# A change to a kernel

A Trainium2 kernel in raw Bass. Each change is traced through the code before it is run; then its result is given, and at the end why.

## The inputs

From the reference program:

~~~python
D_MODEL = 1024
BATCH = 1
SEQ = 256
DEPTH = 1
DEC_BATCH = 8
DEC_SEQ = 1
PAST_LEN = 1024
PAGE_SIZE = 128
HEAD_DIM = 64
A_HEADS = 8
A_WIDTH = A_HEADS * HEAD_DIM
A_DECAY_RANK = 64
A_ICLR_RANK = 64
A_GATE_RANK = 128
A_GN_EPS = 64e-5
B_HEADS = 8
B_KV_HEADS = 2
B_GROUP = B_HEADS // B_KV_HEADS
B_WIDTH = B_HEADS * HEAD_DIM
KV_WIDTH = B_KV_HEADS * HEAD_DIM
CMP_BLOCK = 32
CMP_HIDDEN = 128
SEL_BLOCK = 64
SEL_RATIO = SEL_BLOCK // CMP_BLOCK
TOP_N = 16
WINDOW = 512
Q_BLOCK = 128
FORCE_SCORE = 1e4
N_BUCKETS = 32
MAX_EXACT = N_BUCKETS // 2
MAX_DISTANCE = 1024
N_EXPERTS = 32
TOP_K = 4
D_FF = 1024
SWIGLU_ALPHA = 1.702
SWIGLU_LIMIT = 7.0
MOE_CHUNK = 128
NORM_EPS = 1e-6
NEG_INF = -1e30
A_COLS = (A_WIDTH, A_WIDTH, A_WIDTH, A_DECAY_RANK, A_ICLR_RANK, A_GATE_RANK)
A_PROJ = 3 * A_WIDTH + A_DECAY_RANK + A_ICLR_RANK + A_GATE_RANK
B_PROJ = B_WIDTH + 6 * KV_WIDTH + 3 * B_HEADS
GATE_PROJ = 2 * D_MODEL
MIX_COLS = (A_PROJ, B_PROJ, GATE_PROJ)
~~~

The reference program's inputs, by name, type and shape:

~~~text
x_prompt: float32 [1, 256, 1024]
x_sample: float32 [8, 1, 1024]
cache_cmp_kv: float32 [1, 80, 128, 2, 2, 64]
cache_sel_kv: float32 [1, 80, 128, 2, 2, 64]
state_win_kv: float32 [1, 8, 512, 2, 2, 64]
state_rwkv: float32 [1, 8, 8, 64, 64]
state_rwkv_shift: float32 [1, 8, 1792]
page_table: int32 [8, 8]
norm_attn: float32 [1, 1024]
w_in: float32 [1, 1024, 5144]
mu_shift: float32 [1, 1792]
w0: float32 [1, 512]
w_decay_up: float32 [1, 64, 512]
a0: float32 [1, 512]
w_iclr_up: float32 [1, 64, 512]
w_gate_up: float32 [1, 128, 512]
k_k: float32 [1, 512]
k_a: float32 [1, 512]
r_k: float32 [1, 8, 64]
ln_x_w: float32 [1, 512]
ln_x_b: float32 [1, 512]
pe_cmp_k: float32 [1, 32, 64]
pe_cmp_v: float32 [1, 32, 64]
w_cmp_k1: float32 [1, 2048, 128]
w_cmp_k2: float32 [1, 128, 64]
w_cmp_v1: float32 [1, 2048, 128]
w_cmp_v2: float32 [1, 128, 64]
rel_bias: float32 [32, 8]
w_br_a: float32 [1, 512, 1024]
w_br_b: float32 [1, 512, 1024]
w_out: float32 [1, 1024, 1024]
norm_ffn: float32 [1, 1024]
w_router: float32 [1, 1024, 32]
b_router: float32 [1, 32]
w_up: float32 [1, 32, 1024, 2048]
b_up: float32 [1, 32, 2048]
w_down: float32 [1, 32, 1024, 1024]
b_down: float32 [1, 32, 1024]
norm_final: float32 [1024]
~~~

## The kernel

This version passes the check below. Parts that the changes do not touch are left out, as marked.

~~~python
import math
from contextlib import ExitStack
import numpy as np
import concourse.bass as bass
from concourse import mybir
F32 = mybir.dt.float32
BF16 = mybir.dt.bfloat16
I32 = mybir.dt.int32
U32 = mybir.dt.uint32
ALU = mybir.AluOpType
ACT = mybir.ActivationFunctionType
AX = mybir.AxisListType.X
P = 128
D = 1024
KD = D // P
TP, TS = 256, 8
T = TP + TS
TILES = [(0, P), (P, P), (TP, TS)]
HD = 64
AP_COLS = 1792
NA_T = AP_COLS // P
QT, KVT, GT, MT = 14, 18, 24, 25
NT = 41
CH = 64
NORM_EPS, GN_EPS = 1e-6, 64e-5
NPAGE, PAGE, NB = 8, 128, 8
PAST = NPAGE * PAGE
NEG = -1e30
SCALE = HD ** -0.5
NEXP, TOPK, FF = 32, 4, 1024
# ... lines 31 to 33 left out
SLOTS = 64
MORE = 16
NCHUNK = NEXP + MORE
PRM = {}
# ... lines 38 to 40 left out
    PRM[_n] = _r
    _r += _c
NPRM = _r
def shape_constants():
# ... lines 45 to 73 left out
    rank = np.stack([i[:, None] < i[None, :], np.ones((P, P), bool)], 1).astype(f)
    tok = (P * np.arange(3)[None, :, None] + i[:, None, None]) + np.zeros((1, 1, TOPK), int)
    dest = np.stack([2 * tok + 1, 2 * (TOPK * tok + np.arange(TOPK)) + 1], -1).astype(f)
    pick = (np.arange(NEXP)[:, None] == np.arange(NEXP + 1)[None, :]).astype(f)
    return masks, carry, hot, cmp_seen, cols, samples, numbers, rank, dest, pick
def build(nc, a, o, scratch):
    ctx = ExitStack()
    with ctx:
        stage_sems = []
        def sem(name, lasting=False):
            s = nc.alloc_semaphore(name)
            if not lasting:
                stage_sems.append(s)
            return s
        def clear_semaphores():
# ... lines 89 to 96 stand in the diff
        def stepper(eng, chain):
            def step(ins, signal=None):
                s = signal or chain
                s.n += 1
                ins.then_inc(s.sem, 1)
                eng.wait_ge(s.sem, s.n)
            return step
        act_chain, dve_chain, pool_chain = (Signal(n + "_step", lasting=True) for n in ("act", "dve", "pool"))
        psum = ctx.enter_context(nc.psum_tensor("bank", [P, 8, 512], F32))
        banks = [psum[:, i, :] for i in range(8)]
        masks = sb(ctx, "masks", [P, 3 * P + 11 * CH])
        ident, mean_m, ones_m = (masks[:, P * j:P * j + P] for j in range(3))
        id_m, low_m, up_m, upi_m, level0T_m, *level_m = (masks[:, 3 * P + CH * j:3 * P + CH * j + CH] for j in range(11))
        prm = sb(ctx, "prm", [P, NPRM])
        gain = sb(ctx, "ffn_gain", [P, D])
        R = {}
        after = P
# ... lines 114 to 118 left out
        R["in"] = sem("route_consts_in", True)
        x = sb(ctx, "x", [P, 3, D])
        top_w = sb(ctx, "top_w", [P, 3, TOPK])
        src_row = sb(ctx, "src_row", [P, NCHUNK], U32)
        slot_tw = sb(ctx, "slot_tokens", [P, NCHUNK, 2])
        over = sb(ctx, "overflow", [1, 2 * MORE], I32)
# ... lines 125 to 130 stand in the diff
        outs = Signal("outputs_written", lasting=True)
        win_copied = sem("window_copied", lasting=True)
        yaT = sb(front, "yaT", [P, 4, T])
        C = {}
        def cmp_piece(pool, p):
            src = a["cache_cmp_kv"][0].rearrange("n (q s r) a g d -> (n q s) (r a g d)", q=4, s=8)
            for t in range(2):
                pool.indirect_dma_start(C["raw"][p][:, t, :], None, src,
                                        bass.IndirectOffsetOnAxis(ap=C["idx"][:, p, t:t + 1], axis=0)).then_inc(C["raw_in"][p], 16)
# ... lines 140 to 147 left out
        def rwkv():
# ... lines 149 to 152 left out
            C["hT"] = sb(front, "hT", [P, KD, T])
# ... lines 154 to 163 left out
            with ExitStack() as st:
# ... lines 165 to 171 left out
                br = sb(st, "bt_tok_rb", [P, 16, 2, HD])
# ... lines 173 to 176 left out
        def project(ps, ar, q, wc, av, br, vt, ktt, r, k, v):
            with nc.Block() as block, ExitStack() as st:
                hT = C["hT"]
                w = sb(st, "w_group", [P, 3, KD, 256])
                rows = sb(st, "prm_rows", [NPRM, P])
                ss = sb(st, "square_sums", [P, 3])
# ... lines 183 to 202 left out
                sq, ms, root, xn_ok = sem("squares"), sem("mean_squares"), sem("roots"), sem("xn_ready")
                prmT, pv, hTp, hT_ok = sem("prm_turned"), sem("prev_turned"), sem("h_turned"), sem("h_ready")
                proj, evict = sem("proj_done"), sem("proj_evicted")
                ps_ok, lin, lora, lev = Signal("lora_shift_done"), sem("lora_in_ready"), sem("lora_done"), sem("lora_evicted")
                sq_ok, kkn = sem("kk_squares_ready"), sem("kk_sum_done")
                pre, exps, pv_read = Signal("cum_ready"), sem("exps_done"), Signal("prev_read")
                kvp, kv_ok, shp, sh_ok = sem("kv_turned"), sem("kv_ready"), sem("shift_turned"), sem("shift_ready")
                sh_out = sem("shift_stored")
                smr, smp, sm_ok, sm_st = Signal("sample_ready"), sem("sample_turned"), sem("sample_rows_ready"), sem("sample_stored")
                tin, tokp, tk_a, tk_d = Signal("tok_inputs_ready"), sem("tok_turned"), sem("tok_ready_act"), sem("tok_ready_dve")
# ... lines 213 to 217 left out
                def _(sp):
                    sp.dma_start(x[:, 0, :], a["x_prompt"][0, 0:P, :]).then_inc(x_in, 16)
                    sp.dma_start(x[:, 1, :], a["x_prompt"][0, P:TP, :]).then_inc(x_in, 16)
                    sp.dma_start(x[0:TS, 2, :], a["x_sample"][:, 0, :]).then_inc(x_in, 16)
# ... lines 222 to 233 left out
                    for b, name in enumerate(("cmp", "sel", "win")):
                        for t in range(2):
                            sp.dma_start(o[name + "_p"][0, 0, P * t:P * t + P].rearrange("t a g d -> t (a g d)"),
                                         kvtok[:, t, 256 * b:256 * b + 256]).then_inc(outs.sem, 16)
                        dst = o["win_s"][0, :, 511] if name == "win" else o[name + "_s"][0, :, 0]
                        sp.dma_start(dst.rearrange("t a g d -> t (a g d)"),
                                     kvtok[0:TS, 2, 256 * b:256 * b + 256]).then_inc(outs.sem, 16)
                    outs.n += 16 * 9
                    sp.wait_ge(sm_ok, 6)
                    sp.dma_start(scratch["rwkv_in"].rearrange("c b n -> b c n"), small_rows).then_inc(sm_st, 16)
                    sp.wait_ge(sm_st, 16)
                @block.gpsimd
                def _(pool):
                    pool.dma_start(shift_rows, a["state_rwkv_shift"][0]).then_inc(sh_in, 16)
                    for name, n in (("norm_attn", 8), ("mu_shift", 14), ("w0", 4), ("a0", 4), ("k_k", 4), ("k_a", 4), ("r_k", 4)):
                        src = a[name][0].flatten() if len(a[name].shape) > 2 else a[name][0]
                        pool.dma_start(rows[PRM[name]:PRM[name] + n, :], src.rearrange("(r c) -> r c", c=P)).then_inc(prm_in, 16)
                    pool.dma_start(carry, a["c_carry"]).then_inc(ca_in, 16)
                    pool.wait_ge(sh_ok, 4)
                    pool.dma_start(o["shift_p"][0], shift_out[0:1, :]).then_inc(sh_out, 16)
                    pool.dma_start(o["shift_s"][0], shift_out[1:9, :]).then_inc(sh_out, 16)
                    pool.wait_ge(sh_out, 32)
# ... lines 256 to 322 left out
                def _(dve):
                    step = stepper(dve, dve_chain)
                    tt_, ts_, stt = nc.vector.tensor_tensor, nc.vector.tensor_scalar, nc.vector.scalar_tensor_tensor
# ... lines 326 to 408 left out
                def _(pe):
# ... lines 410 to 441 left out
                    def lora_up(i):
                        cs = slice(P * (i % 4), P * (i % 4) + P)
# ... lines 444 to 468 left out
                    for i in range(6):
                        t0, n = TILES[i // 2]
# ... lines 471 to 501 left out
        def rwkv_chunks(ar, q, bk, wc, av, br, vt, ktt, r, v):
            with nc.Block() as block, ExitStack() as st:
                L, X, Y, AK, RK = (sb(st, "m_" + n, [P, 16, HD]) for n in ("L", "X", "Y", "AK", "RK"))
# ... lines 505 to 527 left out
                def _(sp):
                    heads = lambda t: t.rearrange("b (h d) -> (b h) d", h=8)
                    rows = lambda t, i: t.rearrange("b h i j -> (b h) (i j)")[:, half * HD * i:half * HD * (i + 1)]
                    for i in range(2):
                        ps_ = slice(n * i, n * i + n)
                        sp.dma_start(sS[ps_].rearrange("p i j -> p (i j)"), rows(a["state_rwkv"][0], i)).then_inc(s_in, 16)
                        for c, src in enumerate((0, 1, 2, 3, 5)):
                            sp.dma_start(vec[ps_, c, :], heads(scratch["rwkv_in"][src])).then_inc(s_in, 16)
                        sp.dma_start(val[ps_, :], heads(scratch["rwkv_in"][4])[:, half * i:half * i + half]).then_inc(s_in, 16)
                    cmp_weights(sp, C["w1"], 0, C["w_in"])
                    for i, n_ in enumerate("kv"):
                        sp.dma_start(C["w2"][:, i], a[f"w_cmp_{n_}2"][0]).then_inc(C["w_in"], 16)
                    sp.wait_ge(soe, 1)
                    for g, gs in enumerate(halves_of):
                        sp.dma_start(o["wkv_p"][0, 0].rearrange("(m g) i j -> g i m j", g=2)[g], out_st[gs]).then_inc(wkv_out, 16)
                @block.scalar
                def _(act):
                    copy = lambda dst, src: nc.scalar.activation(dst, src, ACT.Copy)
                    for i in range(N):
                        act.wait_ge(t1d, i + 1)
                        if i >= 2:
                            act.wait_ge(dxd, i - 1)
                        copy(T1[:, 8 * (i % 2):8 * (i % 2) + 8], blocks(i % 2)).then_inc(t1e, 1)
                        if i in (1, 2):
                            tt = i - 1
                            act.wait_ge(akd, tt + 1)
                            copy(av[:, 8 * tt:8 * tt + 8, 1, :], blocks(6 + tt)).then_inc(ake, 1)
                    act.wait_ge(wud, 1)
                    copy(wu[:, 0:8].rearrange("p b c d -> p (b c d)"), psum[:, 0:2, :].rearrange("p a b -> p (a b)")).then_inc(wu_a, 1)
                    for i in range(2):
                        act.wait_ge(nd, i + 1)
                        copy(NS[:, 8 * i:8 * i + 8], blocks(6 + i)).then_inc(ne, 1)
                    act.wait_ge(so, 1)
                    copy(out_st[:], banks[0][:, 0:256].rearrange("p (m t) -> p m t", m=4)).then_inc(soe, 1)
                    act.wait_ge(yd, 1)
                    copy(y[:, :, P:TP].rearrange("p m (c t) -> p c m t", c=2), banks[5].rearrange("p (c m t) -> p c m t", c=2, m=4))
                @block.gpsimd
                def _(pool):
                    step = stepper(pool, pool_chain)
                    tt_ = nc.gpsimd.tensor_tensor
                    pool.wait_ge(C["idx_ok"], 8)
                    cmp_piece(pool, 0)
                    for tt in range(2):
                        bs = slice(8 * tt, 8 * tt + 8)
                        wide = lambda mk: mk[:, None, :].to_broadcast([P, 8, HD])
                        pool.wait_ge(l_ok.sem, tt + 1)
                        step(tt_(X[:, bs], L[:, bs], wide(level_m[0]), ALU.mult))
                        step(tt_(X[:, bs], X[:, bs], wide(id_m), ALU.add), x_ok)
                    for c in range(1, 4):
                        step(tt_(Dg[:, 4 * c:4 * c + 4], id_m[:, None, :].to_broadcast([P, 4, HD]),
                                 wc[:, :, c:c + 1].to_broadcast([P, 4, HD]), ALU.mult), dg_ok)
# ... lines 579 to 828 left out
                    b = scratch["bias"].tensor
# ... lines 830 to 847 left out
                def _(pool):
                    for p in range(1, 8):
                        cmp_piece(pool, p)
                    step = stepper(pool, pool_chain)
                    for m in range(4):
                        pool.wait_ge(aff, m + 1)
                        step(nc.gpsimd.tensor_tensor(y[:, m, :], y[:, m, :], bonus[:, m, :], ALU.add))
                        step(nc.gpsimd.tensor_tensor(yaT[:, m, :], y[:, m, :], C["gate"][:, m, :], ALU.mult))
# ... lines 856 to 1035 left out
        def attend_prompt(sel, rows, qg, yb, B0, B1, gtok, sc_, sel_in, bin_):
            with nc.Block() as block, ExitStack() as st:
# ... lines 1038 to 1056 left out
                def _(sp):
                    sp.dma_start(cseen[:], a["c_cmp_seen"]).then_inc(cin, 16)
                    for g in range(2, NG // 2):
                        sp.wait_ge(mtd, 2 * (g - 1))
                        gate_weights(sp, g)
                    sp.dma_start(sc_["const"][:], a["c_samples"]).then_inc(sc_["in"], 16)
                    sp.dma_start(sc_["bias"], bass.AP(scratch["bias"].tensor, ZERO, [[0, 16], [NX, 8], [1, PAST + 1]])).then_inc(sc_["in"], 16)
                    sp.wait_ge(cin, 16)
                @block.gpsimd
                def _(pool):
                    step = stepper(pool, pool_chain)
                    step(nc.gpsimd.memset(pc[:], 0.0), pc_ok)
                    src = a["cache_sel_kv"][0].rearrange("n (q r) a g d -> (n q) (r a g d)", r=4)
                    step = stepper(pool, pool_chain)
                    step(nc.gpsimd.memset(sc_["Q"], 0.0), sc_["q_ok"])
                    for g, gs in enumerate(halves_of):
                        for j in range(2):
                            for r in range(4):
                                h = 8 * j + 4 * g + r
                                step(nc.gpsimd.tensor_copy(sc_["Q"][gs, 4 * j:4 * j + 4, h], qg[gs, r, TP + 4 * j:TP + 4 * j + 4]), sc_["q_ok"])
                    for s in range(NB):
                        pool.wait_ge(mtd, s + 1)
                        for c in range(2):
                            pool.indirect_dma_start(sel[:, s, c].rearrange("p r n -> p (r n)"), None, src,
                                                    bass.IndirectOffsetOnAxis(ap=rows[:, 2 * s + c:2 * s + c + 1], axis=0)).then_inc(sel_in[s], 16)
                @block.scalar
                def _(act):
# ... lines 1084 to 1091 left out
                    for i, (h, tt) in enumerate(units):
                        nk = P * (tt + 1)
                        act.wait_ge(se_, i + 1)
                        for br in range(2):
                            ins = nc.scalar.activation(s_sb[:, i % 2, br, 0:nk], s_sb[:, i % 2, br, 0:nk], ACT.Exp,
                                                       bias=mx[:, i, br:br + 1], accum_out=den[:, i, br:br + 1])
# ... lines 1098 to 1106 left out
                def _(dve):
                    step = stepper(dve, dve_chain)
                    tt_, ts_, stt = nc.vector.tensor_tensor, nc.vector.tensor_scalar, nc.vector.scalar_tensor_tensor
# ... lines 1110 to 1133 left out
                    def scores(i):
                        h, tt = units[i]
                        nk = P * (tt + 1)
                        bias = (B0, B1)[tt][:, h, ::-1][:, None, :].to_broadcast([P, 2, nk])
# ... lines 1138 to 1168 left out
                def _(pe):
# ... lines 1170 to 1240 left out
                    for i in range(16):
                        lo, n = (0, KD) if i < 8 else (KD // 2 * (i % 2), KD // 2)
# ... lines 1243 to 1248 left out
        def attend_samples(sel, qg, yb, B1, sc_, sel_in, br_in):
            with nc.Block() as block, ExitStack() as st:
                Q, bias, const, c_in = (sc_[z] for z in ("Q", "bias", "const", "in"))
# ... lines 1252 to 1256 left out
                parts = spare[:, 1281:1281 + 16 * HD].rearrange("p (a d) -> p a d", d=HD)
# ... lines 1258 to 1261 left out
                ss, sw, PTc = b1[:, 0:PAST + 1], b1[:, PAST + 1:PAST + 514], b1[:, PAST + 514:PAST + 514 + P]
# ... lines 1263 to 1267 left out
                score, pick, mn = sb(st, "blk_score", [P, 17]), sb(st, "blk_pick", [P, 17]), sb(st, "blk_min", [P, 2])
# ... lines 1269 to 1274 left out
                misc, turned, ev_a, ev_d, acc = (sem("s_" + n) for n in ("misc_scores", "k_turned", "kT_act", "kT_dve", "scores_added"))
# ... lines 1276 to 1287 left out
                def _(sp):
                    for s in range(NB):
                        sp.dma_start(win[s].rearrange("p c n -> p (c n)"),
                                     a["state_win_kv"][0, s].rearrange("(p c) a g d -> p (c a g d)", p=P)).then_inc(w_in, 16)
                    sp.wait_ge(turned, 16)
                    for i, n in enumerate("ab"):
                        for c in range(4):
                            sp.dma_start(sel[:, 4 * i + c, :, :, 0:P], a[f"w_br_{n}"][0][P * c:P * c + P, :].rearrange("p (a b n) -> p a b n", a=2, b=4)).then_inc(br_in, 16)
                    sp.wait_ge(w_in, 16 * NB)
# ... lines 1297 to 1321 left out
                def _(dve):
                    step = stepper(dve, dve_chain)
                    tt_, ts_, stt = nc.vector.tensor_tensor, nc.vector.tensor_scalar, nc.vector.scalar_tensor_tensor
# ... lines 1325 to 1357 left out
                    for c in range(2):
                        part = ss[:, 512 * c:512 * c + 512]
# ... lines 1360 to 1391 left out
                    nc.vector.reduce_sum(y[:], parts.rearrange("p a d -> p d a"), axis=AX).then_inc(y_ok, 1)
                @block.tensor
                def _(pe):
# ... lines 1395 to 1398 left out
                    mmul(banks[0][:, 2 * P:2 * P + 24], one_b, sc_["gtok"][0:TS, 2, :], start=True, stop=True).then_inc(own_d, 1)
# ... lines 1400 to 1414 left out
                    def turn(gi):
                        j, c = groups[gi]
                        for k in range(4):
# ... lines 1418 to 1431 left out
                            mm.then_inc(turned, 1)
# ... lines 1433 to 1439 left out
                    for gi in range(6):
# ... lines 1441 to 1445 left out
                        if gi == 3:
                            pe.wait_ge(cp_ok, 1)
                            mmul(banks[3][:, 128:160], group, sc[:], start=True, stop=True)
                            turned_by_product(banks[3][:, 2 * P:3 * P], sc4[:].rearrange("p a b -> p (a b)"), ident).then_inc(impd, 1)
# ... lines 1450 to 1474 left out
                    for g, gs in enumerate(halves_of):
                        mm = mmul(banks[3 + g][gs, 0:P], y[:], ident, start=True, stop=True)
                    mm.then_inc(yt, 1)
# ... lines 1478 to 1493 stand in the diff
                    for dst, src in ((gain[:], bass.AP(a["norm_ffn"].tensor, 0, [[0, P], [1, D]])),
                                     (R["br"], bass.AP(a["b_router"].tensor, 0, [[0, P], [1, NEXP]])),
                                     (R["wr"], a["w_router"][0].rearrange("(c p) n -> p c n", p=P)),
                                     (R["num"], a["c_numbers"]), (R["rk"], a["c_rank"]), (R["dest"], a["c_dest"])):
# ... lines 1498 to 1503 stand in the diff
                    pool.dma_start(o["win_s"][0, :, 0:511].rearrange("b t a g d -> b (t a g d)"),
                                   a["state_win_kv"][0, :, 1:512].rearrange("b t a g d -> b (t a g d)")).then_inc(win_copied, 16)
                @block.scalar
                def _(act):
# ... lines 1508 to 1530 stand in the diff
                    pe.wait_ge(br_in, 16 * 8)
                    for m in range(KD):
                        if m >= 2:
                            pe.wait_ge(mix_ok, m - 1)
                        for i, src in enumerate((yaT, ybT)):
# ... lines 1536 to 1557 stand in the diff
            work = sb(moe, "ex_work", [P, 8, 512])
            for name, shape, dt in (("ring", [P, 16, 2 * FF], F32), ("bias", [2 * NEXP, 3 * FF], F32), ("pick", [2 * NEXP, NEXP + 1], F32),
                                    ("pick_up", [2 * NEXP, SLOTS], F32), ("pick_down", [2 * NEXP, SLOTS], F32),
# ... lines 1561 to 1568 left out
            for n in ("up_used", "down_used", "x_in", "x_turned", "xT_ready", "up_done", "g_ready", "sig_ready", "h_ready",
                      "h_turned", "hT_ready", "down_done", "y_ready", "tw_read", "back_ready", "comb", "added", "u_read", "idx", "pick_up", "pick_down"):
                S[n] = sem("ex_" + n)
# ... lines 1572 to 1583 stand in the diff
                cnt, extra, base = sb(st, "counts", [P, NEXP]), sb(st, "extra", [P, NEXP]), sb(st, "extra_base", [P, NEXP])
                tmp = sb(st, "route_tmp", [P, NEXP])
# ... lines 1586 to 1668 stand in the diff
                    step(nc.vector.tensor_copy(rank[0:TS, 2, :], banks[5][0:TS, 64:96]))
                    step(nc.vector.tensor_copy(cnt[:], banks[5][:, 96:128]))
                    step(ts_(extra[:], cnt[:], float(SLOTS), None, ALU.is_gt))
# ... lines 1672 to 1690 left out
                    step(stt(ocol[:], first[:], -100.0, ocol[:], ALU.mult, ALU.add))
                    last = lambda ap, n: ap.unsqueeze(3).to_broadcast([P, 3, TOPK, n])
                    step(tt_(xeq[:], num[:, 0:MORE].unsqueeze(1).unsqueeze(1).to_broadcast([P, 3, TOPK, MORE]), last(ocol[:], MORE), ALU.is_equal))
# ... lines 1694 to 1699 stand in the diff
                    for t in range(3):
                        step(ts_(B["iota"][:, P * t:P * t + P], num[:, 0:P], 2.0, float(2 * P * t + 1), ALU.mult, ALU.add))
                    step(tt_(wl[:], upto[:].unsqueeze(1).to_broadcast([1, MORE, NEXP]),
# ... lines 1703 to 1706 left out
                    dve.wait_ge(tab, 1)
                    b7 = banks[6][:, 0:2 * NCHUNK].rearrange("p (a b) -> p a b", a=2)
                    step(ts_(empty[:], b7[:, 0, :], 0.0, 1e6, ALU.is_equal, ALU.mult))
                    step(stt(rows_f[:], b7[:, 0, :], num[:, 2 * P:2 * P + 1], empty[:], ALU.add, ALU.add))
                    step(nc.vector.tensor_copy(src_row[:], rows_f[:]))
                    step(nc.vector.tensor_copy(slot_tw[:].rearrange("p c j -> p j c"), b7))
# ... lines 1713 to 1732 stand in the diff
                            nu = TILES[u][1]
                            mmul(banks[5][0:n, 32 * t:32 * t + 32], rk[0:nu, 0 if u == t else 1, 0:n], asg[0:nu, u, :], start=(u == 0), stop=(u == t))
                    for u, (_, nu) in enumerate(TILES):
                        mm = mmul(banks[5][:, 96:128], rk[0:nu, 1, :], asg[0:nu, u, :], start=(u == 0), stop=(u == 2))
                    mm.then_inc(rkd, 1)
                    for i in range(12):
                        if i % TOPK == 0:
                            pe.wait_ge(cell_ok, i // TOPK + 1)
# ... lines 1741 to 1743 left out
                    mm.then_inc(tab, 1)
# ... lines 1745 to 1749 left out
        def expert_tiles(B, S):
# ... lines 1751 to 1760 left out
            ss = sb(moe, "final_ss", [P, 3])
            sq, ms, root, y_ok = (sem("fin_" + n) for n in ("squares", "ms", "root", "y_ready"))
# ... lines 1763 to 1770 left out
            with nc.Block() as block:
                @block.sync
                def _(sp):
# ... lines 1774 to 1792 left out
                    sp.dma_start(gain[:], bass.AP(a["norm_final"].tensor, 0, [[0, P], [1, D]])).then_inc(g_in, 16)
# ... lines 1794 to 1846 left out
                def _(act):
                    def turned_x(e):
                        act.wait_ge(S["x_turned"], e + 1)
                        nc.scalar.activation(B["xT"][:].rearrange("p a b -> p (a b)"), banks[6][:], ACT.Copy).then_inc(S["xT_ready"], 1)
# ... lines 1851 to 1887 left out
                    def squares(t, n):
# ... lines 1889 to 1987 left out
                def _(pe):
# ... lines 1989 to 1994 left out
                    def turn_h(e):
                        pe.wait_ge(S["h_ready"], e + 1)
                        for k in range(4):
                            mm = nc.tensor.transpose(banks[7][:, P * k:P * k + P], B["h"][:].rearrange("s (p c) -> s c p", c=4)[:, k, :], ident)
                        mm.then_inc(S["h_turned"], 1)
# ... lines 2000 to 2011 left out
                    def up(e, wait, inner=False):
# ... lines 2013 to 2017 left out
                        for n in (0, 2, 1, 3):
                            lo, es = SLOTS * (n % 2), slice(NEXP * (n // 2), NEXP * (n // 2) + NEXP)
                            mmul(banks[n // 2][lo:lo + SLOTS, :], B["pick_up"][es, :], B["bias"][es, 512 * n:512 * n + 512], start=True, stop=False)
                        pe.wait_ge(S["xT_ready"], e + 1)
                        for k in range(KD):
# ... lines 2023 to 2026 left out
                            for n in range(4):
                                lo = SLOTS * (n % 2)
# ... lines 2029 to 2033 left out
                    def down(e, pair, half, wait):
                        pe.wait_ge(S["hT_ready"], e + 1)
# ... lines 2036 to 2074 left out
                    def further(c, e, first):
# ... lines 2076 to 2081 left out
                        pe.wait_ge(xT_ready, c + 1)
                        pe.wait_ge(pick_ok, c + 1)
                        pe.wait_ge(w_in, 256 * (c + 1))
                        for n in range(4):
                            lo = SLOTS * (n % 2)
# ... lines 2087 to 2091 left out
                        pe.wait_ge(h_ready, c + 1)
                        for k in range(4):
                            mm = nc.tensor.transpose(banks[7][:, P * k:P * k + P], B["h"][:, P * k:P * k + P], ident)
                        mm.then_inc(h_turned, 1)
                        pe.wait_ge(hT_ready, c + 1)
                        for n in range(2):
                            lo = SLOTS * n
# ... lines 2099 to 2112 left out
        clear_semaphores()
        attend()
# ... lines 2115 to 2120 stand in the diff
           ("bias", (8, NX), F32), ("h", (T, D), F32)]
INS = ['x_prompt', 'x_sample', 'cache_cmp_kv', 'cache_sel_kv', 'state_win_kv', 'state_rwkv', 'state_rwkv_shift', 'page_table',
# ... lines 2123 to 2129 left out
def kernel(**inputs):
# ... lines 2131 to 2139 left out
    for name, shape in OUTS:
        o[name] = nc.dram_tensor(f"out_{name}", shape, F32, kind="ExternalOutput").ap()
    scratch = {name: nc.dram_tensor(f"scratch_{name}", shape, dt).ap() for name, shape, dt in SCRATCH}
# ... lines 2143 to 2145 left out
~~~

## The check

Each version is built for the chip and then run in the instruction-level simulator with its race detector on. The run must end, and the outputs must be finite and agree with the reference within bounds. A version can fail by a data race, a semaphore race, a deadlock, NaN or inf, wrong values, a read of memory that it has not written, or a refusal by the build. The simulator fills memory that was never written with NaN and refuses most reads of bytes that still belong to an earlier tile. The race detector takes semaphore waits and drains, with what follows from them, as order. Queue order serves between TensorE's matmuls and transposes, except in the row-tile case below; on another engine it does not order a compute instruction's write after an earlier compute instruction's read, whatever the distance. It also counts as data races, when nothing orders them, two engines on one PSUM bank and 32-partition quadrant, reads included; two matmuls from different row tiles of one tiling mode into one bank and quadrant; and two Pool instructions in which different Q7 cores both read or both write the same 16 partitions, the cores being counted from each operand's start partition. A wait on an engine's compute instruction covers its earlier compute instructions. Most reads of SBUF or PSUM bytes last written under another tensor's name are refused, padding included.

## Change 1, to the kernel above

~~~diff
--- before.py
+++ after.py
@@ -89,8 +89,8 @@
             nc.clear_and_free_semaphores(list(stage_sems))
             stage_sems.clear()
             nc.all_engine_barrier()
-        def sb(stack, name, shape, dt=F32):
-            return stack.enter_context(nc.sbuf_tensor(name, shape, dt))
+        def sb(stack, name, shape, dt=F32, side=None):
+            return stack.enter_context(nc.sbuf_tensor(name, shape, dt, side=side))
         class Signal:
             def __init__(self, name, lasting=False):
                 self.sem, self.n = sem(name, lasting), 0
@@ -125,6 +125,8 @@
         def col(name, j=0):
             return prm[:, PRM[name] + j:PRM[name] + j + 1]
         moe = ctx.enter_context(ExitStack())
+        bridge = ctx.enter_context(ExitStack())
+        M = {}
         front = ctx.enter_context(ExitStack())
         pT = sb(front, "pT", [P, NT, T])
         kvtok = sb(front, "kvtok", [P, 3, 768])
@@ -1478,16 +1480,22 @@
         def merge(sel, br_in):
             with nc.Block() as block, ExitStack() as st:
                 mix = sb(st, "mixed", [P, KD, T])
-                oT = sb(st, "outT", [P, KD, T])
+                M["xT"] = sb(bridge, "x_T", [P, KD, T], side="right")
+                M["part"] = sb(bridge, "logit_parts", [P, 2, T], side="right")
+                M["fold"] = sb(bridge, "fold", [P, 2 * NEXP], side="right")
+                xT, part, fold, wr = M["xT"], M["part"], M["fold"], R["wr"]
+                twice = kvtok[:, 0, 0:P]
+                sqT = pT[:, MT:MT + KD, :]
                 ta, tb = (C["gate"][:, 2 * i:2 * i + 2, :] for i in range(2))
-                ab, mix_ok, od, oe, td, te = (sem("mg_" + n) for n in
-                                                    ("ab", "mix_ready", "out", "outT_ready", "turned", "x_ready"))
+                ab, mix_ok, od, oe, twice_ok, wr_ok, sqd, partd, part_a, part_d, x_clear = (sem("mg_" + n) for n in (
+                    "ab", "mix_ready", "out", "xT_ready", "twice_ready", "router_scaled", "squares", "parts", "logits_read", "squares_read", "x_cleared"))
                 root_w = sb(st, "table_of_root", [P, 1])
                 wo_in, x_again = sem("mg_w_out_in"), sem("x_in_again")
                 @block.sync
                 def _(sp):
                     for c in range(KD):
                         sp.dma_start(sel[:, c, :, :, P:256], a["w_out"][0][P * c:P * c + P, :].rearrange("p (a b n) -> p a b n", a=2, b=4)).then_inc(wo_in, 16)
+                    sp.wait_ge(x_clear, 1)
                     for t, (t0, n) in enumerate(TILES):
                         src = a["x_prompt"][0, t0:t0 + n, :] if t < 2 else a["x_sample"][:, 0, :]
                         sp.dma_start(x[0:n, t, :], src).then_inc(x_again, 16)
@@ -1498,6 +1506,7 @@
                         sp.dma_start(dst, src).then_inc(R["in"], 16)
                 @block.gpsimd
                 def _(pool):
+                    nc.gpsimd.memset(x[:, 2, :], 0.0).then_inc(x_clear, 1)
                     pool.wait_ge(wo_in, 16 * KD)
                     pool.wait_ge(x_again, 48)
                     pool.wait_ge(R["in"], 16 * 6)
@@ -1508,23 +1517,31 @@
                     nc.scalar.activation(root_w[:], ident[:, 0:1], ACT.Sqrt)
                     for m in range(KD):
                         act.wait_ge(od, m + 1)
-                        nc.scalar.activation(oT[:, m, :], banks[m % 2][:, 0:T], ACT.Copy, scale=0.5).then_inc(oe, 1)
+                        nc.scalar.activation(xT[:, m, :], banks[m % 2][:, 0:T], ACT.Copy, scale=0.5).then_inc(oe, 1)
+                    act.wait_ge(partd, 1)
+                    nc.scalar.activation(part[:, 0, :], banks[2][:, 0:T], ACT.Copy).then_inc(part_a, 1)
                 @block.vector
                 def _(dve):
                     step = stepper(dve, dve_chain)
                     tt_, stt = nc.vector.tensor_tensor, nc.vector.scalar_tensor_tensor
+                    nc.vector.tensor_scalar(twice, ident, 2.0, None, ALU.mult).then_inc(twice_ok, 1)
+                    nc.vector.memset(fold[:, NEXP:2 * NEXP], 1.0 / (NEXP * D))
+                    for g in range(4):
+                        gs = slice(NEXP * g, NEXP * g + NEXP)
+                        nc.vector.tensor_copy(fold[gs, 0:NEXP], ident[gs, gs])
                     for m in range(KD):
                         dve.wait_ge(ab, m + 1)
                         step(stt(ta[:, m % 2, :], pT[:, MT + m, :], 1.0, banks[2 * (m % 2)][:, 0:T], ALU.add, ALU.mult))
                         step(stt(tb[:, m % 2, :], pT[:, MT + 8 + m, :], 1.0, banks[2 * (m % 2) + 1][:, 0:T], ALU.add, ALU.mult))
                         tt_(mix[:, m, :], ta[:, m % 2, :], tb[:, m % 2, :], ALU.add).then_inc(mix_ok, 1)
                         dve.wait_ge(mix_ok, m + 1)
-                    dve.wait_ge(x_again, 48)
-                    for i in range(6):
-                        n = TILES[i // 2][1]
-                        cs = slice(512 * (i % 2), 512 * (i % 2) + 512)
-                        dve.wait_ge(td, i + 1)
-                        tt_(x[0:n, i // 2, cs], x[0:n, i // 2, cs], banks[4 + i % 2][0:n, :], ALU.add).then_inc(te, 1)
+                    dve.wait_ge(R["in"], 16 * 6)
+                    tt_(wr[:], wr[:], prm[:, PRM["norm_ffn"]:PRM["norm_ffn"] + KD].unsqueeze(2).to_broadcast([P, KD, NEXP]), ALU.mult).then_inc(wr_ok, 1)
+                    for m in range(KD):
+                        dve.wait_ge(oe, m + 1)
+                        tt_(sqT[:, m, :], xT[:, m, :], xT[:, m, :], ALU.mult).then_inc(sqd, 1)
+                    dve.wait_ge(partd, 2)
+                    nc.vector.tensor_copy(part[:, 1, :], banks[3][:, 0:T]).then_inc(part_d, 1)
                 @block.tensor
                 def _(pe):
                     mmul = nc.tensor.matmul
@@ -1536,22 +1553,31 @@
                             for c in range(4):
                                 mm = mmul(banks[2 * (m % 2) + i][:, 0:T], sel[:, 4 * i + c, m // 4, m % 4, 0:P], src[:, c, :], start=(c == 0), stop=(c == 3))
                         mm.then_inc(ab, 1)
-                    pe.wait_ge(mix_ok, KD)
+                    pe.wait_ge(mix_ok, KD - 1)
                     pe.wait_ge(wo_in, 16 * KD)
+                    pe.wait_ge(x_again, 48)
+                    pe.wait_ge(twice_ok, 1)
                     for m in range(KD):
                         if m >= 2:
                             pe.wait_ge(oe, m - 1)
                         for c in range(KD):
-                            mm = mmul(banks[m % 2][:, 0:T], sel[:, c, m // 4, m % 4, P:256], mix[:, c, :], start=(c == 0), stop=(c == KD - 1))
+                            if m == 0 and c == KD - 1:
+                                pe.wait_ge(mix_ok, KD)
+                            mmul(banks[m % 2][:, 0:T], sel[:, c, m // 4, m % 4, P:256], mix[:, c, :], start=(c == 0), stop=False)
+                        for t, (t0, n) in enumerate(TILES):
+                            mm = mmul(banks[m % 2][:, t0:t0 + n], x[:, t, P * m:P * m + P], twice[:, 0:n], start=False, stop=(t == 2))
                         mm.then_inc(od, 1)
-                    pe.wait_ge(oe, KD)
-                    for i in range(6):
-                        t0, n = TILES[i // 2]
-                        if i >= 2:
-                            pe.wait_ge(te, i - 1)
-                        for j in range(4):
-                            mm = nc.tensor.transpose(banks[4 + i % 2][0:n, P * j:P * j + P], oT[:, 4 * (i % 2) + j, t0:t0 + n], ident)
-                        mm.then_inc(td, 1)
+                    pe.wait_ge(wr_ok, 1)
+                    for m in range(KD):
+                        gs = slice(NEXP * (m % 4), NEXP * (m % 4) + NEXP)
+                        pe.wait_ge(oe, m + 1)
+                        mm = mmul(banks[2][gs, 0:T], wr[:, m, :], xT[:, m, :], start=(m < 4), stop=(m >= 4))
+                    mm.then_inc(partd, 1)
+                    for m in range(KD):
+                        gs = slice(NEXP * (m % 4), NEXP * (m % 4) + NEXP)
+                        pe.wait_ge(sqd, m + 1)
+                        mm = mmul(banks[3][gs, 0:T], R["rk"][:, 1, 0:NEXP], sqT[:, m, :], start=(m < 4), stop=(m >= 4))
+                    mm.then_inc(partd, 1)
         B, S = {}, {}
         def expert_buffers():
             front.close()
@@ -1572,12 +1598,13 @@
         def route():
             with nc.Block() as block, ExitStack() as st:
                 h = B["rows"]
-                hT = sb(st, "h_T", [P, KD, T])
+                row_banks = [banks[i] for i in (0, 1, 2, 3, 7, 0)]
+                xT, lparts, fold = M["xT"], M["part"], M["fold"]
                 wr, br, num, rk, dest = (R[z] for z in ("wr", "br", "num", "rk", "dest"))
-                ss = sb(st, "ffn_ss", [P, 3])
+                ss, top_d = sb(st, "ffn_ss", [P, 3]), sb(st, "top_below", [P, 3, TOPK])
                 lg = sb(st, "logits", [P, 3, NEXP])
                 top, topi, topf = sb(st, "top8", [P, 3, 8]), sb(st, "top8_i", [P, 3, 8], U32), sb(st, "top8_f", [P, 3, 8])
-                nmax, tsum = sb(st, "top_nmax", [P, 3]), sb(st, "top_sum", [P, 3])
+                tsum = sb(st, "top_sum", [P, 3])
                 oh = sb(st, "one_hot", [P, 3, TOPK, NEXP])
                 asg = sb(st, "assigned", [P, 3, NEXP])
                 rank = sb(st, "rank", [P, 3, NEXP])
@@ -1586,83 +1613,83 @@
                 rki, part, slot, ocol, first = (sb(st, "rt_" + n, [P, 3, TOPK]) for n in ("rank_k", "part", "slot", "ocol", "first"))
                 cell = sb(st, "cells", [P, 3, TOPK, 2, NCHUNK])
                 ohr, xeq = sb(st, "one_hot_times", [P, 3, TOPK, NEXP]), sb(st, "extra_hit", [P, 3, TOPK, MORE])
-                hit = hT[:].rearrange("p a b -> p (a b)")[:, 0:3 * TOPK * P].rearrange("p (a b c) -> p a b c", a=3, b=TOPK)
+                hit = xT[:].rearrange("p a b -> p (a b)")[:, 0:3 * TOPK * P].rearrange("p (a b c) -> p a b c", a=3, b=TOPK)
                 rows_f = sb(st, "rows_f", [P, NCHUNK])
                 empty = sb(st, "rows_empty", [P, NCHUNK])
                 ov = sb(st, "over_f", [1, 2 * MORE])
                 wl, upto = sb(st, "over_w", [1, MORE, NEXP]), sb(st, "over_upto", [1, NEXP])
                 warm = sb(st, "table_of_exp", [P, 1])
-                b_in, top_ok = sem("ex_bias_in"), Signal("top_w_cleared")
-                ms, root, h_ok, hg_ok, hTd, hTe, lgd, st_, rkd = (sem("rt_" + n) for n in (
-                    "ms", "root", "h_ready", "hg_ready", "h_turned", "hT_ready", "logits", "stored", "ranks"))
-                sq, asg_ok, mxr, ex, cell_ok, tab, cntd = (sem("rt_" + n) for n in ("squares", "assigned_ready", "max_ready", "exp", "cells_ready", "table", "counts"))
+                b_in, ss_ok = sem("ex_bias_in"), Signal("ss_cleared")
+                ms, root, h_ok, hg_ok, td, te, lgd, st_, rkd = (sem("rt_" + n) for n in (
+                    "ms", "root", "h_scaled", "h_ready", "turned", "x_ready", "logits", "stored", "ranks"))
+                rst_ok, msd, asg_ok, mxr, ex, cell_ok, tab = (sem("rt_" + n) for n in (
+                    "rms_ready", "mean_squares", "assigned_ready", "below_ready", "exp", "cells_ready", "table"))
                 @block.sync
                 def _(sp):
-                    for i in range(2):
-                        es = slice(NEXP * i, NEXP * i + NEXP)
-                        sp.dma_start(B["bias"][es, 0:2 * FF], a["b_up"][0]).then_inc(b_in, 16)
-                        sp.dma_start(B["bias"][es, 2 * FF:3 * FF], a["b_down"][0]).then_inc(b_in, 16)
-                        sp.dma_start(B["pick"][es, :], a["c_pick"]).then_inc(b_in, 16)
                     for q in range(4):
                         sp.dma_start(B["ring"][:, 2 * q:2 * q + 2, :], a["w_up"][0][0, 256 * q:256 * q + 256, :].rearrange("(p c) n -> p c n", c=2)
                                      ).then_inc(S["ring_in"][2 * q], 16)
-                    for t, (t0, n) in enumerate(TILES):
-                        sp.wait_ge(hg_ok, t + 1)
-                        sp.dma_start(scratch["h"][t0:t0 + n, :], h[0:n, t, :]).then_inc(st_, 16)
                     for e in range(2):
                         for j in range(2):
                             slot = 8 + 4 * e + 2 * j
                             sp.dma_start(B["ring"][:, slot:slot + 2, :], a["w_down"][0][e, 512 * j:512 * j + 512, :].rearrange("(p b c) n -> p b (c n)", b=2, c=2)).then_inc(S["ring_in"][slot], 16)
-                    sp.wait_ge(st_, 48)
-                    sp.wait_ge(b_in, 96)
+                @block.gpsimd
+                def _(pool):
+                    for i in range(2):
+                        es = slice(NEXP * i, NEXP * i + NEXP)
+                        pool.dma_start(B["bias"][es, 0:2 * FF], a["b_up"][0]).then_inc(b_in, 16)
+                        pool.dma_start(B["bias"][es, 2 * FF:3 * FF], a["b_down"][0]).then_inc(b_in, 16)
+                        pool.dma_start(B["pick"][es, :], a["c_pick"]).then_inc(b_in, 16)
+                    pool.wait_ge(rst_ok, 1)
+                    for t, (t0, n) in enumerate(TILES):
+                        pool.wait_ge(te, 2 * t + 2)
+                        nc.gpsimd.tensor_scalar(h[0:n, t, :], x[0:n, t, :], ss[0:n, t:t + 1], None, ALU.mult).then_inc(h_ok, 1)
+                        pool.wait_ge(h_ok, t + 1)
+                        nc.gpsimd.tensor_tensor(h[0:n, t, :], h[0:n, t, :], gain[0:n, :], ALU.mult).then_inc(hg_ok, 1)
+                        pool.wait_ge(hg_ok, t + 1)
+                        pool.dma_start(scratch["h"][t0:t0 + n, :], h[0:n, t, :]).then_inc(st_, 16)
+                    pool.wait_ge(st_, 48)
+                    pool.wait_ge(b_in, 96)
                 @block.scalar
                 def _(act):
-                    for t, (_, n) in enumerate(TILES):
-                        nc.scalar.activation(h[0:n, t, :], x[0:n, t, :], ACT.Square, accum_out=ss[0:n, t:t + 1]).then_inc(sq, 1)
-                    act.wait_ge(ms, 3)
-                    for t, (_, n) in enumerate(TILES):
-                        nc.scalar.activation(ss[0:n, t:t + 1], ss[0:n, t:t + 1], ACT.Sqrt).then_inc(root, 1)
+                    act.wait_ge(ms, 2)
+                    nc.scalar.activation(ss[:], ss[:], ACT.Sqrt).then_inc(root, 1)
                     nc.scalar.activation(warm[:], ident[:, 0:1], ACT.Exp)
-                    act.wait_ge(top_ok.sem, 1)
+                    for i in range(6):
+                        n = TILES[i // 2][1]
+                        act.wait_ge(td, i + 1)
+                        nc.scalar.activation(x[0:n, i // 2, 512 * (i % 2):512 * (i % 2) + 512], row_banks[i][0:n, :], ACT.Copy).then_inc(te, 1)
                     act.wait_ge(mxr, 1)
-                    for t, (_, n) in enumerate(TILES):
-                        nc.scalar.activation(top_w[0:n, t, :], top[0:n, t, 0:TOPK], ACT.Exp, bias=nmax[0:n, t:t + 1],
-                                             accum_out=tsum[0:n, t:t + 1]).then_inc(ex, 1)
+                    nc.scalar.activation(top_w[:], top_d[:], ACT.Exp).then_inc(ex, 1)
                 @block.vector
                 def _(dve):
                     step = stepper(dve, dve_chain)
                     tt_, ts_, stt = nc.vector.tensor_tensor, nc.vector.tensor_scalar, nc.vector.scalar_tensor_tensor
                     red = nc.vector.reduce_sum
-                    dve.wait_ge(R["in"], 16 * 6)
-                    for k in range(KD):
-                        dve.wait_ge(hTd, k + 2)
-                        ts_(hT[:, k, 0:TP], banks[k % 2][:, 0:TP], col("norm_ffn", k), None, ALU.mult).then_inc(hTe, 1)
-                    tt_(hT[:, :, TP:T], banks[6][:, 0:KD * TS].rearrange("p (k t) -> p k t", t=TS),
-                        prm[:, PRM["norm_ffn"]:PRM["norm_ffn"] + KD].unsqueeze(2).to_broadcast([P, KD, TS]), ALU.mult).then_inc(hTe, 1)
-                    dve.wait_ge(sq, 3)
+                    means = lambda lo, hi, n: banks[5][0:n, 0:3 * NEXP].rearrange("p (t c) -> p t c", t=3)[:, lo:hi, 0]
+                    step(nc.vector.memset(ss[:], 1.0), ss_ok)
+                    step(nc.vector.memset(lg[:], 0.0))
+                    step(nc.vector.memset(rank[:], 0.0))
+                    dve.wait_ge(msd, 1)
+                    ts_(ss[:, 0:2], means(0, 2, P), NORM_EPS, None, ALU.add).then_inc(ms, 1)
+                    ts_(ss[0:TS, 2:3], means(2, 3, TS), NORM_EPS, None, ALU.add).then_inc(ms, 1)
+                    dve.wait_ge(root, 1)
+                    nc.vector.reciprocal(ss[:], ss[:]).then_inc(rst_ok, 1)
+                    dve.wait_ge(rst_ok, 1)
+                    dve.wait_ge(lgd, 1)
                     for t, (_, n) in enumerate(TILES):
-                        ts_(ss[0:n, t:t + 1], ss[0:n, t:t + 1], 1.0 / D, NORM_EPS, ALU.mult, ALU.add).then_inc(ms, 1)
-                    dve.wait_ge(root, 3)
-                    for t, (_, n) in enumerate(TILES):
-                        step(nc.vector.reciprocal(ss[0:n, t:t + 1], ss[0:n, t:t + 1]))
-                        stt(h[0:n, t, :], x[0:n, t, :], ss[0:n, t:t + 1], gain[0:n, :], ALU.mult, ALU.mult).then_inc(hg_ok, 1)
-                    step(nc.vector.memset(lg[:], 0.0))
-                    step(nc.vector.memset(top_w[:], 0.0), top_ok)
-                    step(nc.vector.memset(rank[:], 0.0))
-                    for t, (_, n) in enumerate(TILES):
-                        dve.wait_ge(lgd, t + 1)
-                        step(stt(lg[0:n, t, :], banks[2 + t][0:n, 0:NEXP], ss[0:n, t:t + 1], br[0:n, :], ALU.mult, ALU.add))
+                        step(stt(lg[0:n, t, :], banks[4][0:n, NEXP * t:NEXP * t + NEXP], ss[0:n, t:t + 1], br[0:n, :], ALU.mult, ALU.add))
                         step(nc.vector.max(top[:, t, :], lg[:, t, :]))
                         step(nc.vector.max_index(topi[:, t, :], top[:, t, :], lg[:, t, :]))
-                    ts_(nmax[:], top[:, :, 0], -1.0, None, ALU.mult).then_inc(mxr, 1)
+                    tt_(top_d[:], top[:, :, 0:TOPK], top[:, :, 0:1].to_broadcast([P, 3, TOPK]), ALU.subtract).then_inc(mxr, 1)
                     step(nc.vector.tensor_copy(topf[:], topi[:]))
                     step(tt_(oh[:], num[:, 0:NEXP].unsqueeze(1).unsqueeze(1).to_broadcast([P, 3, TOPK, NEXP]), topf[:, :, 0:TOPK].unsqueeze(3).to_broadcast([P, 3, TOPK, NEXP]), ALU.is_equal))
                     red(asg[:], oh[:].rearrange("p t k e -> p t e k"), axis=AX).then_inc(asg_ok, 1)
                     step(tt_(cell[:, :, :, 0, 0:NEXP], oh[:], dest[:, :, :, 0].unsqueeze(3).to_broadcast([P, 3, TOPK, NEXP]), ALU.mult))
-                    dve.wait_ge(ex, 3)
-                    for t, (_, n) in enumerate(TILES):
-                        step(nc.vector.reciprocal(tsum[0:n, t:t + 1], tsum[0:n, t:t + 1]))
-                        step(ts_(top_w[0:n, t, :], top_w[0:n, t, :], tsum[0:n, t:t + 1], None, ALU.mult))
+                    dve.wait_ge(ex, 1)
+                    step(red(tsum[:], top_w[:], axis=AX))
+                    step(nc.vector.reciprocal(tsum[:], tsum[:]))
+                    step(tt_(top_w[:], top_w[:], tsum[:].unsqueeze(2).to_broadcast([P, 3, TOPK]), ALU.mult))
                     step(tt_(cell[:, :, :, 1, 0:NEXP], oh[:], top_w[:].unsqueeze(3).to_broadcast([P, 3, TOPK, NEXP]), ALU.mult))
                     dve.wait_ge(rkd, 1)
                     step(nc.vector.tensor_copy(rank[:, 0:2, :].rearrange("p a b -> p (a b)"), banks[5][:, 0:64]))
@@ -1694,6 +1721,7 @@
                     for j in range(2):
                         step(tt_(cell[:, :, :, j, 0:NEXP], cell[:, :, :, j, 0:NEXP], last(first[:], NEXP), ALU.mult))
                         step(tt_(cell[:, :, :, j, NEXP:NCHUNK], xeq[:], last(top_w[:] if j else dest[:, :, :, 0], MORE), ALU.mult))
+                    dve.wait_ge(td, 6)
                     for t in range(3):
                         tt_(hit[:, t], num[:, P:2 * P].unsqueeze(1).to_broadcast([P, TOPK, P]), slot[:, t].unsqueeze(2).to_broadcast([P, TOPK, P]),
                             ALU.is_equal).then_inc(cell_ok, 1)
@@ -1713,20 +1741,18 @@
                 @block.tensor
                 def _(pe):
                     mmul = nc.tensor.matmul
-                    for k in range(KD):
-                        mm = nc.tensor.transpose(banks[6][:, TS * k:TS * k + TS], x[0:TS, 2, P * k:P * k + P], ident[0:TS, 0:TS])
-                    mm.then_inc(hTd, 1)
-                    for k in range(KD):
-                        if k >= 2:
-                            pe.wait_ge(hTe, k - 1)
-                        for t in range(2):
-                            mm = nc.tensor.transpose(banks[k % 2][:, P * t:P * t + P], x[:, t, P * k:P * k + P], ident)
-                        mm.then_inc(hTd, 1)
-                    pe.wait_ge(hTe, KD + 1)
-                    for t, (t0, n) in enumerate(TILES):
-                        for k in range(KD):
-                            mm = mmul(banks[2 + t][0:n, 0:NEXP], hT[:, k, t0:t0 + n], wr[:, k, :], start=(k == 0), stop=(k == KD - 1))
-                        mm.then_inc(lgd, 1)
+                    for lo, signal in ((1, msd), (0, lgd)):
+                        for t, (t0, n) in enumerate(TILES):
+                            mm = mmul(banks[4 + lo][0:n, NEXP * t:NEXP * t + NEXP], lparts[:, lo, t0:t0 + n],
+                                      fold[:, NEXP * lo:NEXP * lo + NEXP], start=True, stop=True)
+                        mm.then_inc(signal, 1)
+                    for i in range(6):
+                        t0, n = TILES[i // 2]
+                        if i == 5:
+                            pe.wait_ge(te, 1)
+                        for j in range(4):
+                            mm = nc.tensor.transpose(row_banks[i][0:n, P * j:P * j + P], xT[:, 4 * (i % 2) + j, t0:t0 + n], ident)
+                        mm.then_inc(td, 1)
                     pe.wait_ge(asg_ok, 1)
                     for t, (t0, n) in enumerate(TILES):
                         for u in range(t + 1):
@@ -2115,6 +2141,7 @@
         clear_semaphores()
         expert_buffers()
         route()
+        bridge.close()
         experts()
 CONST_NAMES = ("c_masks", "c_carry", "c_hot", "c_cmp_seen", "c_cols", "c_samples", "c_numbers", "c_rank", "c_dest", "c_pick")
 SCRATCH = [("rwkv_in", (6, TS, 512), F32), ("rwkv_out", (TS, 512), F32),
~~~

### Trace

1. Hunks in order.
- `sb` gains `side`.
- `bridge` stack and `M` come before `front`.
- merge: `oT` goes. `x_T`, `logit_parts` and `fold` arrive on the right side. `twice` is a view of `kvtok`, `sqT` a view of `pT[:, 25:33]`. New semaphores are added.
- merge sp waits for `x_clear`, and Pool clears `x[:, 2, :]`.
- merge Activation writes `xT` and `part[:, 0]`. Vector builds `twice` and `fold`, scales `wr`, squares `xT` and copies bank 3.
- merge PE adds the residual by product, then makes the 32-row parts in banks 2 and 3.
- route: `hT` goes, Activation refills `x` from `row_banks`, Pool scales and stores `h`, statistics come from banks 4 and 5, `top_d` replaces `nmax`, and `hit` overlays `xT`.
- `bridge.close()` follows route.

2. Is bank 0 or 1 overwritten while Vector reads it, now that PE waits only for `mix_ok` 7? Vector at m=6 reads banks 0 and 1, and at m=7 banks 2 and 3. `mix_ok` 7 follows the m=6 reads. PE then writes bank 0 for m=0 with c=0..6, whose `mix` rows are finished, and `pe.wait_ge(mix_ok, KD)` stands before c=7. Bank 1 comes later still. For m=2, `oe` 1 frees bank 0; for m=7, `oe` 6 frees bank 1. Closed.

3. Does the residual product give the right sum? The c=0 product starts bank columns 0:264 and the rest accumulate. Then `x[:, t, P*m:...]` times `twice[:, 0:n]` adds 2x in columns 0:128, 128:256 and 256:264 with `start=False`. The bits are set there, so the product adds. Scale 0.5 gives x plus half the mix, as before. `stop` comes only on the last window's product, and on the hardware, the Trainium skill ("PSUM — Partial Sum Buffer") says, the last flag has no effect and a synchronised read of a partial sum is allowed.

4. For t=2 all 128 rows of `x` are contracted, while the DMA loads 8. Who writes rows 8..127? `nc.gpsimd.memset(x[:, 2, :], 0.0).then_inc(x_clear, 1)`; sp waits for it before its x loads, and PE waits for `x_again` 48. The zeros are under x's name. `twice` is covered by `twice_ok`.

5. Is anything still reading `kvtok` when Vector writes `twice`? The project block's stores signal `outs.sem`, and the visible lines hold no wait on it. That wait is not printed. The old order bears on this: after merge, `front.close()` frees this memory and route's sp loads ring slots at once with no `outs` wait. Merge's printed waits do not include it either. What orders the stores therefore most plausibly lies before merge.
`sqT` overwrites `pT` tiles 25..32. Their readers are Vector's `stt`, each followed by a step wait, so this is ordered.

6. Are `wr`, `rk` and `fold` written before use? Vector waits `R["in"]` 96 before scaling `wr`, PE waits `wr_ok`, and `sqd` follows the same 96, which covers `rk`. sp needs only `x_clear` and Pool clears first, so no cycle forms. `fold[gs, 0:32] = ident[gs, gs]` is a diagonal block for every g, and the other half is a memset, so all 64 columns exist. The block end orders them before route.

7. Do the 32-row products disturb each other? m=0..3 start quadrants 0..3 of bank 2, and m=4..7 accumulate there. The same skill page puts a start's clearing at bank times quadrant, so the groups are independent. Each uses all 128 rows, so no row tiles differ. Bank 2 is free, since `wr_ok` follows the m=7 reads. Activation reads bank 2 after `partd` 1 while PE writes bank 3; Vector reads bank 3 after `partd` 2. All 128 partitions of `part` get written.

8. Are the numbers right? Squares: each quadrant holds 32 equal rows of its two blocks' sums. The sum over 128 rows times 1/(32·1024) is the mean. Logits: the fold adds four quadrants of (wr·gain)·x; Vector applies the reciprocal root and `br`. Both match the removed computation.

9. Route statistics: `ss` is set to 1.0, `msd` precedes both `ts_`, `ms` 2 precedes the root, and `root` 1 precedes the reciprocal. Rows 8.. of column 2 stay 1. Bank 5 is rewritten for ranks only after `asg_ok`, later than the means read. Bank 4 is not reused by a printed line.

10. Transposes: banks are 0,1,2,3,7,0, and i=5 waits `te` 1, so bank 0 was read. Activation waits `td` i+1 and writes x. Pool for t=0, 1, 2 waits `te` 2, 4, 6, then `h_ok`, then `hg_ok`, before its store. Every operand starts at partition 0 in SBUF, so the Q7 partition split agrees. Do hidden later PE lines meet Activation's reads of bank 7 or 0? `cell_ok` follows `ex`, and `ex` follows all six copies on Activation with its later semaphore covering them. Ordered.

11. `hit` over `xT`: 1536 of 2112 elements, written after `td` 6. The logit products read `lparts`, not `xT`. Closed.

12. `top_w` padding rows in t=2 become 0.25 instead of 0. Could they reach the table? Lines 1741 to 1743 are left out. The destination half of `cell` already had nonzero padding rows in the old version, so a contraction over them would already have spoiled row numbers. Exp of zero differences is finite, and `tsum` is 4 there.

13. The removed `hg_ok` wait ahead of ring slots 8..15: the old code never waited on `st_` there, so `h` likely does not lie in those slots. Bias loads move to Pool, with `b_in` 96 and `st_` 48 waited for there. The old `top_ok` and hT waits leave along with their data.

14. Space: merge swaps 8448 bytes for 10816; route drops 8448 of `hT` and holds the same 10816. Growth is about 2.3 KiB and the total cannot be formed. `bridge` is on the right, so closing `front` first does not break nesting.

15. Forecast: the riskiest new access with a printed closing line is the 128-row read of `x[:, 2]`, closed by the memset, `x_clear` and `x_again`. What orders the `kvtok` stores before `twice`, and the space total, remain as residual risks. No failure follows from the printed lines, so a pass is expected.

Verdict before the run: it passes the check (chance of passing: 79 in 100).

### Result

The version passed the check.

## Why change 1 passed

A near version failed with a data race:

~~~text
PsumBankConflict: PSUM bank conflict (core 0): DVE READ(bank) and the earlier PE WRITE(bank) both use PSUM bank 4, partitions 0-31, and nothing orders them: the earlier instruction is PE instruction #2300 and engine DVE is only synchronized with PE instructions through #2298.
Prior Instruction I-5049 :  PE Matmult out=[dt.float32@bank_set+2112:[[4096, 128], [1, 32]]] in=[dt.float32@fold_set:[[64, 128], [1, 32]], dt.float32@logit_parts_set+128:[[528, 128], [1, 128]]] start_tensor_calc=True stop_tensor_calc=True tile_size=(128, 128) tile_position=(0, 0) 
[cut]
~~~

From that version to this one:

~~~diff
--- before.py
+++ after.py
@@ -1667,5 +1667,5 @@
                     tt_, ts_, stt = nc.vector.tensor_tensor, nc.vector.tensor_scalar, nc.vector.scalar_tensor_tensor
                     red = nc.vector.reduce_sum
-                    means = lambda lo, hi, n: banks[4][0:n, 0:3 * 2 * NEXP].rearrange("p (t c) -> p t c", t=3)[:, lo:hi, NEXP]
+                    means = lambda lo, hi, n: banks[5][0:n, 0:3 * NEXP].rearrange("p (t c) -> p t c", t=3)[:, lo:hi, 0]
                     step(nc.vector.memset(ss[:], 1.0), ss_ok)
                     step(nc.vector.memset(lg[:], 0.0))
@@ -1679,5 +1679,5 @@
                     dve.wait_ge(lgd, 1)
                     for t, (_, n) in enumerate(TILES):
-                        step(stt(lg[0:n, t, :], banks[4][0:n, 2 * NEXP * t:2 * NEXP * t + NEXP], ss[0:n, t:t + 1], br[0:n, :], ALU.mult, ALU.add))
+                        step(stt(lg[0:n, t, :], banks[4][0:n, NEXP * t:NEXP * t + NEXP], ss[0:n, t:t + 1], br[0:n, :], ALU.mult, ALU.add))
                         step(nc.vector.max(top[:, t, :], lg[:, t, :]))
                         step(nc.vector.max_index(topi[:, t, :], top[:, t, :], lg[:, t, :]))
@@ -1744,5 +1744,5 @@
                     for lo, signal in ((1, msd), (0, lgd)):
                         for t, (t0, n) in enumerate(TILES):
-                            mm = mmul(banks[4][0:n, 2 * NEXP * t + NEXP * lo:2 * NEXP * t + NEXP * lo + NEXP], lparts[:, lo, t0:t0 + n],
+                            mm = mmul(banks[4 + lo][0:n, NEXP * t:NEXP * t + NEXP], lparts[:, lo, t0:t0 + n],
                                       fold[:, NEXP * lo:NEXP * lo + NEXP], start=True, stop=True)
                         mm.then_inc(signal, 1)
~~~

The easiest place to break is the fold at the start of route's PE block. The `lo = 1` products make the mean squares and signal `msd`. PE then goes straight on to the `lo = 0` logit products, with no wait between, while Vector, released by `msd`, reads `means(...)`.

This version writes them through `banks[4 + lo]`: mean squares in bank 5, logits in bank 4. Vector reads bank 4 only after `dve.wait_ge(lgd, 1)`. The transposes use `row_banks` 0, 1, 2, 3, 7, 0, and bank 5 is rewritten for the ranks only after `asg_ok`.

The near version put both sets in bank 4, in different columns. Its message names a PE write at `bank_set+2112`. Bank 4 starts at 4·512 = 2048, and the remaining 64 is `2 * NEXP * t` for t = 1, `lo = 0`; `fold_set` with no offset and `logit_parts_set+128` agree. Vector was ordered only through PE #2298, likely the `msd` product, and #2300 is two later. The Vector read is not named; it is likely the first `means` read.

The deciding rule is in the message and on the skill page "PSUM — Partial Sum Buffer": two engines on one bank and 32-partition quadrant must be ordered, even on disjoint columns.

On a chip. No chip run of this version is shown, and a pass in the simulator leaves that open.

The trace in hindsight. The forecast was right. Step 9 came nearest: it has `msd` before the reads and bank 5 rewritten "only after `asg_ok`". It never asks what PE writes between `msd` and `lgd`, so the bank split, which is the real protection, goes unstated, and step 15 names the `x[:, 2]` read as riskiest instead.

Step 5 on the `outs` wait, step 12 on the lines that build the table, and step 13 on where `h` lies rest on left-out lines or inference. The pass shows that the checker found no fault in those places and that the space in step 14 sufficed. It does not show which line orders the `kvtok` stores.

To carry over. When one engine signals after the first group of matmuls and goes on to a second group without waiting, check that the second group's PSUM bank differs from the one the released reader uses; separate columns of one bank and quadrant do not help.
